# A change to a kernel

A Trainium2 kernel in Tile. Each change is traced through the code before it is run; then its result is given, and at the end why.

## The inputs

From the reference program:

~~~python
D_MODEL = 1024
BATCH = 1
SEQ = 512
DEPTH = 2
CTX_LEN = 256
GRID_W = 64
N_EVEN = (DEPTH + 1) // 2
N_ODD = DEPTH // 2
EPS = 1e-6
MLA_HEADS = 8
QK_NOPE = 64
QK_ROPE = 32
QK_HEAD = QK_NOPE + QK_ROPE
V_HEAD = 64
Q_LORA = 384
KV_LORA = 256
ROPE_BASE = 10000.0
Q_BLOCK = 128
FNET_GROUPS = 4
FNET_GROUP_W = 128
FNET_W = FNET_GROUPS * FNET_GROUP_W
CONF_GROUPS = 4
CONF_W = 512
CONF_WIDTH = 31
SC_W = 512
SC_WIDTH = 3
D_FF = -(-8 * D_MODEL // (3 * 256)) * 256
EVEN_KV_END = Q_LORA + KV_LORA + QK_ROPE
EVEN_IN = EVEN_KV_END + FNET_W
EVEN_MIX = MLA_HEADS * V_HEAD + FNET_W
ODD_IN = 2 * CONF_W + 3 * SC_W
ODD_MIX = CONF_W + SC_W
kernel_name = 'hybrid_mla_fnet_conformer_shortconv_dit'
_drawn_inputs = setup_inputs
def setup_inputs(seed: int = 0) -> dict:
    key = jax.random.key(seed)
    keys = iter(jax.random.split(key, 40))
    def normal(shape, scale):
        return jax.random.normal(next(keys), shape, jnp.float32) * scale
    def gain(shape):
        return 1.0 + 0.05 * jax.random.normal(next(keys), shape, jnp.float32)
    E, O, L, D = N_EVEN, N_ODD, DEPTH, D_MODEL
    return {
        'x': normal((BATCH, SEQ, D), 1.0),
        'c': normal((BATCH, D), 1.0),
        'ctx': normal((BATCH, CTX_LEN, D), 1.0),
        'c_ctx': normal((D,), 1.0),
        'ada_w': normal((L, D, 6 * D), 0.5 * D ** -0.5),
        'ada_b': normal((L, 6 * D), 0.02),
        'norm1_g': gain((L, D)),
        'norm2_g': gain((L, D)),
        'ffn_w1': normal((L, D, D_FF), D ** -0.5),
        'ffn_w3': normal((L, D, D_FF), D ** -0.5),
        'ffn_w2': normal((L, D_FF, D), D_FF ** -0.5),
        'a_w_in': normal((E, D, EVEN_IN), D ** -0.5),
        'a_q_ln_g': gain((E, Q_LORA)),
        'a_kv_ln_g': gain((E, KV_LORA)),
        'a_w_uq': normal((E, Q_LORA, MLA_HEADS, QK_HEAD), Q_LORA ** -0.5),
        'a_w_uk': normal((E, KV_LORA, MLA_HEADS, QK_NOPE), KV_LORA ** -0.5),
        'a_w_uv': normal((E, KV_LORA, MLA_HEADS, V_HEAD), KV_LORA ** -0.5),
        'a_q_norm_g': gain((E, QK_HEAD)),
        'a_k_norm_g': gain((E, QK_HEAD)),
        'a_w_out': normal((E, EVEN_MIX, D), EVEN_MIX ** -0.5),
        'b_w_in': normal((O, D, ODD_IN), D ** -0.5),
        'b_conf_dw': normal((O, CONF_WIDTH, CONF_W), CONF_WIDTH ** -0.5),
        'b_conf_dw_b': normal((O, CONF_W), 0.02),
        'b_conf_ln_g': gain((O, CONF_W)),
        'b_conf_ln_b': normal((O, CONF_W), 0.02),
        'b_sc_dw': normal((O, SC_WIDTH, SC_W), SC_WIDTH ** -0.5),
        'b_w_out': normal((O, ODD_MIX, D), ODD_MIX ** -0.5),
    }
def setup_inputs(seed=0):
    import zlib
    import numpy as np
    out = dict(_drawn_inputs(seed))
    spreads = {}
    factors = {'ctx': 7.054,
     'c_ctx': 2.785,
     'a_q_ln_g': 8.0,
     'a_kv_ln_g': 8.0,
     'a_w_uq': 3.09,
     'a_w_uk': 3.393,
     'a_q_norm_g': 8.0,
     'a_k_norm_g': 8.0,
     'b_conf_dw_b': 8.0,
     'b_conf_ln_g': 49.45,
     'b_conf_ln_b': 122.67,
     'norm2_g': 5.574}
    for name, (base, spread) in spreads.items():
        noise = np.random.default_rng([zlib.crc32(name.encode()), seed]).standard_normal(out[name].shape)
        drawn = base * np.exp(spread * noise) if base else spread * noise
        out[name] = jnp.asarray(drawn.astype(out[name].dtype))
    for name, factor in factors.items():
        out[name] = (out[name] * factor).astype(out[name].dtype)
    return out
~~~

## The kernel

This version passes the check below. Parts that the changes do not touch are left out, as marked.

~~~python
from contextlib import ExitStack
import numpy as np
import concourse.bass as bass
import concourse.tile as tile
from concourse import mybir
from concourse._compat import with_exitstack
F32 = mybir.dt.float32
F32R = mybir.dt.float32r
BF16 = mybir.dt.bfloat16
AF = mybir.ActivationFunctionType
ALU = mybir.AluOpType
AX = mybir.AxisListType
PSUM = bass.MemoryType.PSUM
P = 128
D = 1024
KT = 8
S = 512
HS = 256
CT = 256
NK = CT + S
NH = 8
DH = 96
# ... lines 23 to 42 stand in the diff
    ("ada_b", 96), ("norm1", 16), ("norm2", 16), ("qln", 3), ("kvln", 2), ("qg", 1), ("kg", 1),
    ("dw", 124), ("dwb", 4), ("lng", 4), ("lnb", 4), ("scdw", 12),
):
    _VEC[_n] = (_off, _w)
    _off += _w
NVEC = _off
@with_exitstack
# ... lines 50 to 56 stand in the diff
    const = ctx.enter_context(tc.tile_pool(name="const", bufs=1))
    units = ctx.enter_context(tc.tile_pool(name="units", bufs=3))
    big = ctx.enter_context(tc.tile_pool(name="big", bufs=1))
    tmp = ctx.enter_context(tc.tile_pool(name="tmp", bufs=4))
    sm = ctx.enter_context(tc.tile_pool(name="sm", bufs=4))
    pp = ctx.enter_context(tc.tile_pool(name="pp", bufs=8, space=PSUM))
    uid = [0]
    def nm(base):
        uid[0] += 1
        return f"{base}_{uid[0]}"
    def ps(shape=(P, S)):
        return pp.tile([P, S], F32, tag="ps", name=nm("ps"))
    def t2k(n=S):
        return tmp.tile([P, n], F32, tag="t", bufs=TB, name=nm("t"))
    def slot(i, shape, dt=F32):
        return big.tile(shape, dt, tag=f"S{i}", name=nm(f"s{i}"))
    def f32(ap):
        return ap.bitcast(F32)
# ... lines 75 to 84 stand in the diff
    def raw_unit(src, n):
        raw = units.tile([P, D], F32, tag="wraw", bufs=RB, name=nm("wraw"))
        nc.sync.dma_start(raw[:, :n], src)
        return raw
    def mm3(o, wh, wl, ah, al, start, stop):
        T.matmul(o, wh, ah, start=start, stop=False)
        T.matmul(o, wh, al, start=False, stop=False)
        T.matmul(o, wl, ah, start=False, stop=stop)
    ones = const.tile([P, P], F32, name="ones")
    V.memset(ones, 1.0)
    sel = const.tile([P, 2], F32, name="sel")
    V.memset(sel, 0.0)
# ... lines 97 to 100 left out
    scb = const.tile([P, D], F32, name="scb")
    crow = units.tile([P, D], F32, tag="ada", bufs=AB, name="crow")
    nc.sync.dma_start(crow[0:1, :], cc[0:1, :])
    A.activation(crow[0:1, :], crow[0:1, :], AF.Silu)
    X = [const.tile([P, S], F32, name=f"x{k}") for k in range(KT)]
    for k in range(KT):
        nc.sync.dma_start(X[k], xT[k])
# ... lines 108 to 114 left out
    def rsqrt_small(dst, src, n):
        G.tensor_tensor(dst, src, nhalf.to_broadcast([P, n]), ALU.pow)
    def ada_tile(dst, idx, src, scv, raw=None, pin=False):
        if raw is None:
            raw = units.tile([P, D], F32, tag="ada", bufs=AB, name=nm("ada"))
            nc.sync.dma_start(raw, src)
        i = V.tensor_tensor_reduce(raw, raw, scv, 1.0, vc("ada_b", idx), ALU.mult, ALU.add, accum_out=dst)
# ... lines 122 to 124 left out
        if c % 2 and (c < 16 or 24 <= c < 40):
            g = vc("norm1", l * 8 + c // 2) if c < 16 else vc("norm2", l * 8 + (c - 24) // 2)
            A.activation(dst, dst, AF.Identity, scale=g, bias=g)
    mods = {}
    def ada_jobs(l, key, base, n, pin=True):
        m = const.tile([P, n], F32, name=f"m_{l}_{key}")
        mods[l, key] = m
        return [lambda j=j: ada_tile(m[:, j:j + 1], l * 48 + base + j, ada[l * 48 + base + j], scb, pin=pin)
                for j in range(n)]
    def shift_col(m):
        return lambda k: m[:, 2 * k:2 * k + 1]
    def scale_col(m):
        return lambda k: m[:, 2 * k + 1:2 * k + 2]
    bg = []
    def pump(n):
        for _ in range(min(n, len(bg))):
            bg.pop(0)()
    def rstd_1(stat_mms, n, count):
        nt = n // P
        st = ps()
        for t in range(nt):
            stat_mms(st[:, 2 * t:2 * t + 2], t)
        ms = sm.tile([P, 4], F32, tag="ms", name=nm("ms"))
        V.tensor_scalar(ms[:, :nt], st[:, 0:2 * nt:2], 1.0 / count, EPS, ALU.mult, ALU.add)
        r = sm.tile([P, 4], F32, tag="r", name=nm("r"))
        rsqrt_small(r[:, :nt], ms[:, :nt], nt)
        return r
    def rstd_2(r, n):
        b = ps()
        for t in range(n // P):
            T.matmul(b[:, t * P:(t + 1) * P], r[:, t:t + 1].to_broadcast([P, P]), ident, start=True, stop=True)
        return b
    def acc_stats(acc):
        return lambda o, t: T.matmul(o, acc[:, t * P:(t + 1) * P], ones[:, 0:2], start=True, stop=True)
    def rb_copy(b, n):
# ... lines 160 to 169 stand in the diff
        hh = [slot(0, [P, 4, S], F32R), slot(1, [P, 4, S], F32R)]
        hl = [slot(2, [P, 4, S], F32R), slot(3, [P, 4, S], F32R)]
        return (lambda k, a=0, b=S: hh[k // 4][:, k % 4, a:b]), (lambda k, a=0, b=S: hl[k // 4][:, k % 4, a:b])
# ... lines 173 to 186 stand in the diff
            self.tiles(i, NK2, KT)
        def tiles(self, i, k0, k1):
# ... lines 189 to 195 stand in the diff
    def tick():
        for d in list(delayed):
            d[0] -= 1
            if d[0] <= 0:
                delayed.remove(d)
                d[1]()
    def flush():
        while delayed:
            tick()
    def residual(m, psum, gcol, a, b, sq):
        V.scalar_tensor_tensor(X[m][:, a:b], psum, gcol, X[m][:, a:b], ALU.mult, ALU.add)
        if sq is None:
            return
        if m == 0:
            accs[sq] = tmp.tile([P, S], F32, tag="acc", bufs=1, name=nm("acc"))
            A.activation(accs[sq][:, a:b], X[m][:, a:b], AF.Square)
        else:
            s = t2k()
            A.activation(s[:, a:b], X[m][:, a:b], AF.Square)
            V.tensor_add(accs[sq][:, a:b], accs[sq][:, a:b], s[:, a:b])
    cps = [ps(), ps()]
    for i in range(2):
        T.matmul(cps[i], ones[0:1, :], crow[0:1, i * S:(i + 1) * S], start=True, stop=True)
    wps = ps()
    def warm(n, src):
        for _ in range(n):
            T.matmul(wps[:, :P], ones, src[:, :P], start=True, stop=True)
    acc0 = tmp.tile([P, S], F32, tag="acc", bufs=1, name="acc0")
    for k in range(KT):
        q = acc0 if k == 0 else t2k()
        tc.keep_in_program_order(A.activation(q, X[k], AF.Square))
        if k > 0:
            warm(WU[0] if k < KT - 1 else WU[1], X[k])
            V.tensor_add(acc0, acc0, q)
    for i in range(2):
        tc.keep_in_program_order(A.copy(scb[:, i * S:(i + 1) * S], cps[i]))
    m0 = const.tile([P, 16], F32, name="m0")
    h_hi, h_lo = alloc_h()
    wkv = [slot(4 + i, [P, 4, 2, 256], F32R) for i in range(2)]
    wkr = slot("6a", [P, KT, 2, 32], F32R)
    sccb = slot("6b", [P, D])
    wfn = [slot(7 + i, [P, 2, 2, S], F32R) for i in range(4)]
    def wkvt(k, hl, i):
        return wkv[k // 4][:, k % 4, hl, i * P:(i + 1) * P] if i < 2 else wkr[:, k, hl, :]
    cqw = {}
    kv_ps, kr_ps, fn_ps = [], None, []
    for k in range(KT):
        apair = slot((11, 12, 13)[k % 3], [P, 2, D])
        for s in range(2):
            nc.sync.dma_start(apair[:, s, :], ada[2 * k + s])
        raw = units.tile([P, D], F32, tag="wraw", bufs=RB, name=nm("wraw"))
        nc.sync.dma_start(raw[:, :800], w_in0[k])
        parts = ((wkv[k // 4][:, k % 4], raw[:, :256]), (wkr[:, k], raw[:, 256:288]), (wfn[k // 2][:, k % 2], raw[:, 288:800]))
        def hi_parts():
            for d, r in parts:
                A.copy(d[:, 0, :], r)
        def lo_parts():
            for d, r in parts:
                (G if d is parts[1][0] else V).tensor_sub(d[:, 1, :], r, f32(d[:, 0, :]))
# ... lines 255 to 258 left out
        if k == 0:
            r0 = rstd_1(acc_stats(acc0), S, D)
            warm(WU[2], X[0])
            b = rstd_2(r0, S)
            warm(WU[3], X[1])
            kv_ps = [ps(), ps()]
            kr_ps = ps()
            fn_ps = [ps() for _ in range(4)]
# ... lines 267 to 269 left out
        norm_tile(X[k], b if k == 0 else rb0, scale_col(m0)(k), shift_col(m0)(k), h_hi(k), h_lo(k))
        if k in CQK:
            cqw[len(cqw)] = unit(w_cq[len(cqw)], D)
        if k == 0:
            lo_parts()
            rb0 = tmp.tile([P, S], F32, tag="acc", bufs=1, name="rb0")
            A.copy(rb0, b)
        st, sp = k == 0, k == KT - 1
        for i in range(2):
            mm3(kv_ps[i], wkvt(k, 0, i), wkvt(k, 1, i), h_hi(k), h_lo(k), st, sp)
        mm3(kr_ps[:32], wkvt(k, 0, 2), wkvt(k, 1, 2), h_hi(k), h_lo(k), st, sp)
        for i in range(4):
            c = slice(i * P, (i + 1) * P)
            mm3(fn_ps[i], wfn[k // 2][:, k % 2, 0, c], wfn[k // 2][:, k % 2, 1, c], h_hi(k), h_lo(k), st, sp)
    kr = const.tile([P, 6, 32], F32, name="kr")
    def kr_tok(p, t0, nt):
        kT = t2k()
        A.copy(kT[:32, :nt * P], p[:32, :nt * P])
        o = ps()
        def piece(t):
            T.transpose(o[:, t * 32:(t + 1) * 32], kT[:32, t * P:(t + 1) * P], ident[:32, :32])
# ... lines 291 to 297 left out
    s9, s10 = slot(9, [P, 2048], F32R), slot(10, [P, 2048], F32R)
    ckv_h, ckv_l = (t[:, :2 * NK].rearrange("p (i c) -> p i c", i=2) for t in (s9, s10))
    xf = slot(7, [P, 4, S])
    r_kv = sm.tile([P, 6], F32, tag="r_kv", bufs=1, name="r_kv")
    r_q = sm.tile([P, 4], F32, tag="r_q", bufs=1, name="r_q")
    def evac_lat(psums, n, hi, lo, gname, r_dst, count):
        sqt = []
        for i, p in enumerate(psums):
            q = t2k()
            A.activation(q[:, :n], p[:, :n], AF.Square)
# ... lines 308 to 312 left out
            A.activation(hi[i], p[:, :n], AF.Identity, scale=g)
            if lo is None:
                continue
            V.scalar_tensor_tensor(lo[i], p[:, :n], g, f32(hi[i]), ALU.mult, ALU.subtract)
        nt = n // P
        st = ps()
        def piece(t, i):
            T.matmul(st[:, 2 * t:2 * t + 2], sqt[i][:, t * P:(t + 1) * P], ones[:, 0:2],
                     start=(i == 0), stop=(i == len(sqt) - 1))
            if t == nt - 1 and i == len(sqt) - 1:
                ms = sm.tile([P, 4], F32, tag="ms", name=nm("ms"))
# ... lines 324 to 329 left out
    for i in range(4):
        A.copy(xf[:, i, :], fn_ps[i])
# ... lines 332 to 346 left out
    def weave(main, *fillers):
        n = len(main)
        done = [0] * len(fillers)
        for i, m in enumerate(main):
            m()
            for j, f in enumerate(fillers):
# ... lines 353 to 357 left out
    A.activation(sccb, sccb, AF.Silu)
    cx = slot(13, [P, KT, CT])
# ... lines 360 to 362 left out
    def ctx_ada(k, s):
        def f():
# ... lines 365 to 367 left out
            if s == 0:
                cst["a"] = slot((11, 12, None, 14, 2, 3, 2, 3)[k], [P, 2, D])
# ... lines 370 to 372 left out
    def ctx_sq(k):
        def f():
            if k == 0:
                cst["acc"] = tmp.tile([P, S], F32, tag="acc", bufs=1, name="cacc")
                A.activation(cst["acc"][:, :CT], cx[:, 0, :], AF.Square)
            else:
                q = t2k()
                A.activation(q[:, :CT], cx[:, k, :], AF.Square)
                V.tensor_add(cst["acc"][:, :CT], cst["acc"][:, :CT], q[:, :CT])
        return f
    def ctx_s1():
        cst["dg"] = rstd_1(acc_stats(cst["acc"][:, :CT]), CT, D)
    def ctx_s2():
        cst["rb"] = rb_copy(rstd_2(cst["dg"], CT), CT)
    def ctx_h(k):
        def f():
            if k == 0:
                cst["h"] = [slot(i, [P, KT, CT], F32R) for i in (2, 3)]
            hh, hl = cst["h"]
            norm_tile(cx[:, k, :], cst["rb"], scale_col(cm)(k), shift_col(cm)(k), hh[:, k, :], hl[:, k, :])
        return f
    cq_ps = []
    def cq_unit(i):
        def f():
            wh, wl = cqw.get(i) or unit(w_cq[i], D)
            p = ps()
            for k in range(KT):
                c = slice(k * P, (k + 1) * P)
                mm3(p, wh[:, c], wl[:, c], h_hi(k), h_lo(k), k == 0, k == KT - 1)
# ... lines 402 to 405 left out
    ada_c = [ctx_ada(k, s) for k in range(KT) for s in range(2)]
    csq = [ctx_sq(k) for k in range(KT)]
    cjobs = csq[:4] + ada_c[:4] + csq[4:] + ada_c[4:8] + [ctx_s1] + ada_c[8:12] + [ctx_s2] + ada_c[12:]
    cjobs += [ctx_h(k) for k in range(KT)]
# ... lines 410 to 413 left out
    s14 = slot(14, [P, 3, S])
    cq_t = [s14[:, i, :] for i in range(3)]
    def out_proj(w_src, nk, hi, lo, gcol, sq, nxt=None):
        ust = {}
        pm = 8 // nk
        def step(m, a, b, k0=0, k1=nk):
            def f():
                if m // pm not in ust:
                    ust[m // pm] = unit(w_src[m // pm], D)
                wh, wl = ust[m // pm]
                if ("p", m) not in ust:
                    ust["p", m] = ps()
                p = ust["p", m][:, a:b]
                for k in range(k0, k1):
                    c = slice(((m % pm) * nk + k) * P, ((m % pm) * nk + k + 1) * P)
                    mm3(p, wh[:, c], wl[:, c], hi(k, a, b), lo(k, a, b), k == 0, k == nk - 1)
                if k1 == nk:
                    residual(m, p, gcol[:, m:m + 1], a, b, sq)
            return f
        if nxt is None:
# ... lines 434 to 436 left out
        steps = early + [step(m, 0, S, nk - 1 if m < len(early) else 0) for m in range(h)] + [step(m, 0, HS) for m in range(h, 8)]
        tail = [step(m, HS, S) for m in range(h, 8)]
        tail.insert(a2, lambda: nxt.s2(0))
        tail.insert(a1, lambda: nxt.s1(0))
        return steps + tail + [lambda: nxt.s3(0)]
    yf_h = slot(11, [P, 4, S], F32R)
    yf_l = slot(12, [P, 4, S], F32R)
    fst = {}
    def f_load():
        fst["cs"] = slot(8, [P, 4, 512])
# ... lines 447 to 517 left out
    def kv_a(t):
        def f():
            tc_ = slice(t * P, (t + 1) * P)
            ukh, ukl = kst["uk"]
            kp = ps()
            for i in range(2):
                c = slice(i * S, (i + 1) * S)
                mm3(kp, ckv_h[:, i, tc_], ckv_l[:, i, tc_], ukh[:, c], ukl[:, c], i == 0, i == 1)
            rc = r_kv[:, t:t + 1]
            q = t2k()
            A.activation(q, kp, AF.Square, scale=rc)
            ss = sm.tile([P, NH], F32, tag="ss", name=nm("ss"))
            V.reduce_sum(ss, q.rearrange("p (h c) -> p h c", c=64), axis=AX.X)
            V.tensor_scalar(ss, ss, krs[:, t:t + 1], 1.0 / DH, ALU.add, ALU.mult)
            rh = sm.tile([P, NH], F32, tag="rh", name=nm("rh"))
# ... lines 533 to 535 left out
    def kv_v(t):
        def f():
            tc_ = slice(t * P, (t + 1) * P)
            uvh, uvl = kst["uv"]
            rc = r_kv[:, t:t + 1]
            vp = ps()
            for i in range(2):
                c = slice(i * S, (i + 1) * S)
                mm3(vp, ckv_h[:, i, tc_], ckv_l[:, i, tc_], uvh[:, c], uvl[:, c], i == 0, i == 1)
            A.activation(vh[t], vp.rearrange("p (h c) -> p h c", c=64), AF.Identity, scale=rc)
        return f
    def kv_b(t):
        def f():
            kp, rh = kst[t]
            rs = sm.tile([P, NH], F32, tag="rs", name=nm("rs"))
            V.tensor_scalar(rs, rh, r_kv[:, t:t + 1], None, ALU.mult)
            if ktok[t // 2] is None:
                ktok[t // 2] = slot((1, 0, 3)[t // 2], [P, 2, NH, DH])
# ... lines 554 to 560 left out
    def q_load():
        u = slot(1, [P, 2, 768])
        nc.sync.dma_start(u, w_uq[0:2].rearrange("i p c -> p i c"))
        kst["uq"] = [u[:, 0, :], u[:, 1, :], raw_unit(w_uq[2], 768)]
    def q_a(t):
        def f():
            uq = kst["uq"]
            tc_ = slice(t * P, (t + 1) * P)
            ss = sm.tile([P, NH], F32, tag="ss", name=nm("ss"))
            qps = []
            for hf in range(2):
                p = ps()
                c = slice(hf * 384, (hf + 1) * 384)
                for i in range(3):
                    T.matmul(p[:, :384], cq_t[i][:, tc_], uq[i][:, c], start=(i == 0), stop=(i == 2))
                qps.append(p)
                q = t2k()
                A.activation(q[:, :384], p[:, :384], AF.Square, scale=r_q[:, t:t + 1])
                V.reduce_sum(ss[:, hf * 4:hf * 4 + 4], q[:, :384].rearrange("p (h c) -> p h c", c=DH), axis=AX.X)
            V.tensor_scalar(ss, ss, 1.0 / DH, EPS, ALU.mult, ALU.add)
            rh = sm.tile([P, NH], F32, tag="rh", name=nm("rh"))
# ... lines 582 to 584 left out
    def q_b(t):
        def f():
            qps, rh = kst["q", t]
            rs = sm.tile([P, NH], F32, tag="rs", name=nm("rs"))
            V.tensor_scalar(rs, rh, r_q[:, t:t + 1], None, ALU.mult)
            if qtok[t // 2] is None:
                qtok[t // 2] = slot((7, 8)[t // 2], [P, 2, NH, DH])
            qd = qtok[t // 2][:, t % 2]
            for hf in range(2):
                V.tensor_mul(qd[:, hf * 4:hf * 4 + 4, :], qps[hf][:, :384].rearrange("p (h c) -> p h c", c=DH),
                             rs[:, hf * 4:hf * 4 + 4].unsqueeze(2).to_broadcast([P, 4, DH]))
            q1t, q2t = tabs["q"]
            r2 = t2k()
# ... lines 598 to 606 left out
    def ctx_proj():
        hc_h, hc_l = cst["h"]
        kvc_ps = [ps(), ps()]
        krc_ps = ps()
        for i in range(2):
            for k in range(KT):
                mm3(kvc_ps[i][:, :CT], wkvt(k, 0, i), wkvt(k, 1, i),
                    hc_h[:, k, :], hc_l[:, k, :], k == 0, k == KT - 1)
        for k in range(KT):
            mm3(krc_ps[:32, :CT], wkvt(k, 0, 2), wkvt(k, 1, 2), hc_h[:, k, :], hc_l[:, k, :], k == 0, k == KT - 1)
# ... lines 617 to 628 left out
    A.copy(identr, ident)
    def a_alloc():
        for i in (2, 13):
            kt = slot(i, [P, 2048], F32R)
            kTt.append(kt[:, :2 * NK].rearrange("p (s c) -> p s c", s=2))
            if i == 2:
                ost["nmx"] = kt[:, 2 * NK:2 * NK + 388].rearrange("p (t c) -> p t c", t=4)
                G.memset(f32(ost["nmx"]), 0.0)
            G.memset(f32(kTt[-1][96:97, 0, :]), 1.0)
        ost["qT"] = slot(14, [P, 2, 2, S], F32R)
        p5 = slot(5, [P, 2, D])
        ost["pb"] = [None, p5[:, 0], None, p5[:, 1], None, slot("6b", [P, D])]
    ost = {}
    def tr_evac(dst, o, n, p, g):
        A.activation(dst[0:96, 0, o:o + n], p[:96, :n], AF.Identity, scale=g)
        V.scalar_tensor_tensor(dst[0:96, 1, o:o + n], p[:96, :n], g, f32(dst[0:96, 0, o:o + n]),
                               ALU.mult, ALU.subtract)
    def a_trq(h):
        def f():
            qT = ost["qT"][:, h % 2]
            p = ps()
            for t in range(4):
                T.transpose(p[:96, t * P:(t + 1) * P], qtok[t // 2][:, t % 2, h, :], ident)
            tr_evac(qT, 0, S, p, vc("qg")[:96])
        return f
    def a_trk(h, a, n):
        def f():
            p = ps()
            for t in range(n):
                T.transpose(p[:96, t * P:(t + 1) * P], ktok[(a + t) // 2][:, (a + t) % 2, h, :], ident)
# ... lines 659 to 662 left out
    def a_max(h, tp):
        def f():
            kT, qT = kTt[h % 2], ost["qT"][:, h % 2]
            if tp == 0:
                ost["mx", h] = sm.tile([P, 8], F32, tag="mx", name=nm("mx"))
            mx = ost["mx", h]
            pb = ps()
            for s in range(2):
                t = tp * 2 + s
                p = ps()
                T.matmul(p, qT[:96, 0, t * P:(t + 1) * P], kT[:96, 0, 0:S], start=True, stop=True)
                T.matmul(pb[:, s * 256:(s + 1) * 256], qT[:96, 0, t * P:(t + 1) * P], kT[:96, 0, S:NK],
                         start=True, stop=True)
                V.reduce_max(mx[:, t:t + 1], p, axis=AX.X)
            V.reduce_max(mx[:, 4 + 2 * tp:6 + 2 * tp], pb.rearrange("p (s c) -> p s c", c=256), axis=AX.X)
# ... lines 678 to 681 left out
    def a_row(h):
        def f():
            qT = ost["qT"][:, h % 2]
            p = ps()
            for t in range(4):
                T.matmul(p[:97, t * P:(t + 1) * P], ost["nmx"][:, t, :], identr, start=True, stop=True)
            A.copy(qT[96:97, 0, :], p[96:97, :])
        return f
    def a_score(h, tp):
        def f():
            kT, qT = kTt[h % 2], ost["qT"][:, h % 2]
            raw = ost["pb"][(3 * h + tp) % 6]
            if raw is None:
                raw = units.tile([P, D], F32, tag="wraw", bufs=RB, name=nm("praw"))
            for s in range(2):
                t = tp * 2 + s
                c = slice(t * P, (t + 1) * P)
                p = ps()
                T.matmul(p, kT[:97, 0, c], qT[:97, 0, :], start=True, stop=False)
                T.matmul(p, kT[:96, 0, c], qT[:96, 1, :], start=False, stop=False)
                T.matmul(p, kT[:96, 1, c], qT[:96, 0, :], start=False, stop=True)
                A.activation(raw[:, s * S:(s + 1) * S], p, AF.Exp, scale=float(DH) ** -0.5)
            ost["p", h, tp] = raw
        return f
    def a_av(j, tp):
        def f():
            if tp == 0:
                ost["o", j], ost["su", j] = ps(), ps()
            p, su = ost["o", j], ost["su", j]
            for s in range(2):
                t = tp * 2 + s
                for x in range(2):
                    T.matmul(p[64 * x:64 * x + 64, :], vh[t][:, 2 * j + x, :], ost["p", 2 * j + x, tp][:, s * S:(s + 1) * S],
                             start=(t == 0), stop=(t == 5))
            for s in range(2):
                for x in range(2):
                    g = 32 * (2 * x + s)
                    T.matmul(su[g:g + 32, :], ones[:, 0:32], ost["p", 2 * j + x, tp][:, s * S:(s + 1) * S],
                             start=(tp == 0), stop=(tp == 2), tile_position=(0, g))
            if tp == 2:
                ost["sr", j] = t2k()
                A.copy(ost["sr", j], su)
                ost["or"] = t2k()
                A.copy(ost["or"], p)
        return f
    def a_nrm(j, i):
        def f():
            if i == 0:
                st = ps()
                for t in range(4):
                    T.matmul(st[:, 2 * t:2 * t + 2], ost["sr", j][:, t * P:(t + 1) * P], sel, start=True, stop=True)
                r = sm.tile([P, 8], F32, tag="rs", name=nm("rs"))
                V.reciprocal(r, st[:, 0:8])
                ost["r"] = r
            elif i == 1:
                ost["rb"] = ps()
                for t in range(4):
                    for x in range(2):
                        T.matmul(ost["rb"][64 * x:64 * x + 64, t * P:(t + 1) * P],
                                 ost["r"][:, 2 * t + x:2 * t + x + 1].to_broadcast([P, 64]), ident, start=True, stop=True)
            else:
                if j % 2 == 0:
                    o_t.append(slot((9, 10)[j // 2], [P, 2, 2, S], F32R))
                d = o_t[j // 2][:, j % 2]
                V.tensor_mul(ost["or"], ost["or"], ost["rb"])
                split(d[:, 0, :], d[:, 1, :], ost["or"])
# ... lines 748 to 754 left out
    for h in range(NH):
        made = {f"s{i}": a_score(h, i) for i in range(3)}
        if h + 1 < NH:
            made.update(m0=a_max(h + 1, 0), m1=a_max(h + 1, 1), row=a_row(h + 1))
        if h + 2 < NH:
            made.update(tq=a_trq(h + 2), tk=a_trk(h + 2, 2, 4), tc=a_trk(h + 2, 0, 2))
        j = h // 2
        made.update({f"v{i}": a_av(j, i) for i in range(3)})
        if j > 0:
            made.update({f"p{i}": a_av(j - 1, i) for i in range(3)})
            made.update({f"n{i}": a_nrm(j - 1, i) for i in range(3)})
        asteps += [made[x] for x in (EVEN_ORDER, ODD_ORDER)[h % 2].split() if x in made]
    g1s = ada_jobs(0, "g1", 16, 8)
# ... lines 768 to 780 stand in the diff
            raw = raw_unit(src, D)
            u = slot(i, [P, 2, D], F32R)
            split(u[:, 0, :], u[:, 1, :], raw)
            head.append((u[:, 0, :], u[:, 1, :]))
        return head
    oout = out_proj(w_out0, 8, mix(0), mix(1), mods[0, "g1"], "n2_0", n2_0)
    end = {f"p{i}": a_av(NH // 2 - 1, i) for i in range(3)}
    end.update({f"n{i}": a_nrm(NH // 2 - 1, i) for i in range(3)})
    last, pos = [], 0
    for x in END_ORDER.split():
        if x == "O":
            last.append(oout[pos])
            pos += 1
        else:
            last.append(end[x])
    weave(last, (g1s + s2s)[SA1:])
# ... lines 797 to 799 left out
    def proj(srcs, nrm, done, first=3, lo_eng=None, head=()):
        hh, hl = nrm.h
        n = len(srcs)
        head = list(head)
        head += [unit(s, D, lo_eng) for s in srcs[len(head):first]]
        pss = [ps() for _ in range(first)]
        def mm(u, k, a, b):
            c = slice(k * P, (k + 1) * P)
            wh, wl = head[u]
            mm3(pss[u][:, a:b], wh[:, c], wl[:, c], hh(k, a, b), hl(k, a, b), k == 0, k == KT - 1)
        for k in range(KT):
            for u in range(first):
                mm(u, k, 0, HS)
            if k == PH[0]:
                nrm.s1(1)
            if k == PH[1]:
                nrm.s2(1)
                nrm.s3(1)
        for u in range(first):
            for k in range(KT):
                mm(u, k, HS, S)
            done(u, pss[u])
        for i in range(first, n):
            wh, wl = unit(srcs[i], D, lo_eng)
            p = ps()
            for k in range(KT):
# ... lines 826 to 834 stand in the diff
                s = t2k()
                A.activation(s, p, AF.Silu)
                held[f] = s
# ... lines 838 to 871 stand in the diff
    bg.extend(ada_jobs(0, "g2", 40, 8))
    bg.extend(ada_jobs(1, "s1", 0, 16))
    bg.extend(ada_jobs(1, "g1", 16, 8))
    bg.extend(ada_jobs(1, "s2", 24, 16))
    bg.extend(ada_jobs(1, "g2", 40, 8))
    n1_1 = ffn(0, n2_0, head0, "n1_1",
               lambda: Norm("n1_1", mods[1, "s1"]))
    cbuf = slot(12, [P, 2, 1028])
    sc_h = slot(13, [P, 4, S], F32R)
    sc_l = slot(14, [P, 4, S], F32R)
    cf = {}
    st1 = {}
# ... lines 884 to 896 left out
    def conv_jobs(j, cp):
        acc = ps()
        both = slot(8 + j, [P, 2, S])
# ... lines 900 to 903 left out
        def first():
            A.activation(acc, cp[:, 0:S], AF.Identity, scale=vec[:, o:o + 1], bias=vc("dwb", j))
        def tap(dst, src, w):
            V.scalar_tensor_tensor(dst, cp[:, w:w + S], vec[:, o + w:o + w + 1], src, ALU.mult, ALU.add)
        def gtap(w):
            d = part if w == nd else cbuf[:, w % 2, 516:516 + S]
            A.activation(d, cp[:, w:w + S], AF.Identity, scale=vec[:, o + w:o + w + 1])
            if w > nd:
                G.tensor_add(part, part, d)
# ... lines 913 to 926 left out
    def ln(j):
        acc = st1["acc", j]
        p = ps()
        T.matmul(p, ones, acc, start=True, stop=True)
        V.scalar_tensor_tensor(acc, p, -1.0 / P, acc, ALU.mult, ALU.add)
        q = t2k()
        A.activation(q, acc, AF.Square)
        def s1():
            dg = rstd_1(acc_stats(q), S, P)
            later(1, lambda: s2(dg))
        def s2(dg):
            V.tensor_mul(acc, acc, rstd_2(dg, S))
            y = t2k()
            A.activation(y, acc, AF.Silu, scale=vc("lng", j), bias=vc("lnb", j))
            cf[j] = slot((4, 5, "6a", 7)[j], [P, 2, S], F32R)
            split(cf[j][:, 0, :], cf[j][:, 1, :], y)
        later(1, s1)
    order = [(x, int(g[1])) for g in MIX_ORDER.split() for x in ("ga" if g[0] == "G" else "cxb")]
    uidx = {"a": 0, "g": 4, "b": 8, "c": 12, "x": 16}
    def done1(i, p):
        kind, j = order[i]
        if kind == "g":
            s = t2k()
            A.activation(s, p, AF.Sigmoid)
            st1["g"] = s
        elif kind == "a":
            cp = slot((4, 5, "6a", 7)[j], [P, 542])
            G.memset(cp[:, 0:15], 0.0)
            G.memset(cp[:, 527:542], 0.0)
            V.tensor_mul(cp[:, 15:527], p, st1["g"])
            cq_.append(conv_jobs(j, cp))
        elif kind == "c":
            s = t2k()
            A.copy(s, p)
            st1["c"] = s
        elif kind == "x":
            u = cbuf[:, 0, 0:514]
            G.memset(u[:, 0:1], 0.0)
            G.memset(u[:, 513:514], 0.0)
            V.tensor_mul(u[:, 1:513], p, st1["c"])
            o = _VEC["scdw"][0] + 3 * j
            y = t2k()
            A.activation(y, u[:, 0:512], AF.Identity, scale=vec[:, o:o + 1])
# ... lines 970 to 972 left out
        else:
            y = t2k()
            V.tensor_mul(y, p, st1["y"])
            split(sc_h[:, j, :], sc_l[:, j, :], y)
        cpump(PU)
        gpump(GU)
        tick()
    proj([w_in1[uidx[k] + j] for k, j in order], n1_1, done1, lo_eng=G)
    g1b = mods[1, "g1"]
    for f in out_proj(w_out1[1], 4, lambda k, a, b: sc_h[:, k, a:b], lambda k, a, b: sc_l[:, k, a:b], g1b, None):
        f()
        cpump(PU)
        gpump(GU)
# ... lines 986 to 992 stand in the diff
    ffn(1, n2_1, head1)
def _consts():
    t = np.arange(S)
    inv = (np.float32(10000.0) ** (-np.arange(8, dtype=np.float32) / np.float32(8))).astype(np.float32)
    ang = np.concatenate([(t // 64).astype(np.float32)[:, None] * inv, (t % 64).astype(np.float32)[:, None] * inv], -1)
    rope = np.concatenate([np.cos(ang), np.sin(ang)], -1).astype(np.float32)
    rope = rope.reshape(4, P, 32).transpose(1, 0, 2)
    i = np.arange(P)
    a = 2 * np.pi * np.outer(i, i) / P
    d128 = (np.concatenate([np.cos(a), np.sin(a)], 1) / np.sqrt(P)).astype(np.float32)
    a = 2 * np.pi * (np.outer(np.arange(S), np.arange(257)) % S) / S
    dft = (np.concatenate([np.cos(a), np.sin(a[:, 1:256])], 1) / np.sqrt(S)).astype(np.float32)
    return rope, d128, dft.reshape(4, P, 512).transpose(1, 0, 2), np.eye(P, dtype=np.float32)
def _unit_cols(w, m):
    k, n = w.shape
    return w.reshape(k // P, P, n // m, m).transpose(2, 1, 0, 3).reshape(n // m, P, (k // P) * m)
def kernel(**inputs):
    import concourse.bacc as _bacc
    from concourse.bass_utils import run_bass_kernel_spmd as _run
    v = {k: np.asarray(a) for k, a in inputs.items()}
    def cols(a):
        return a.reshape(-1, P).T
# ... lines 1015 to 1018 left out
        ordr += [base + 16 + i for i in range(8)]
    ada = v["ada_w"].reshape(2, D, 48, P).transpose(0, 2, 3, 1)[:, ordr].reshape(96, P, D)
    ada_b = v["ada_b"].reshape(2, 48, P)[:, ordr].reshape(96, P).T
    one = np.ones(32, np.float32)
    dw = v["b_conf_dw"][0].reshape(31, 4, P).transpose(2, 1, 0).reshape(P, 124)
    scdw = v["b_sc_dw"][0].reshape(3, 4, P).transpose(2, 1, 0).reshape(P, 12)
    def gcol(a):
        return np.concatenate([a[:64], one, one])[:, None]
    vecs = np.concatenate([
        ada_b, cols(v["norm1_g"]), cols(v["norm2_g"]), cols(v["a_q_ln_g"]), cols(v["a_kv_ln_g"]),
        gcol(v["a_q_norm_g"][0]), gcol(v["a_k_norm_g"][0]), dw, cols(v["b_conf_dw_b"]), cols(v["b_conf_ln_g"]),
        cols(v["b_conf_ln_b"]), scdw], 1)
    rope, d128, dft, ident = _consts()
# ... lines 1032 to 1037 stand in the diff
        "cc": np.stack([v["c"][0], v["c_ctx"]]),
        "ada": ada,
        "vecs": vecs,
        "rows": np.concatenate([v["a_q_norm_g"], v["a_k_norm_g"]], 1),
        "rope": rope, "ident": ident, "dft128": d128, "dft": dft,
        "w_in0": wi[:, 384:].reshape(8, P, 800),
        "w_cq": _unit_cols(wi[:, :384], P),
        "w_uq": v["a_w_uq"][0].reshape(3, P, 768),
        "w_uk": v["a_w_uk"][0].reshape(2, P, 512).transpose(1, 0, 2).reshape(P, 1024),
        "w_uv": v["a_w_uv"][0].reshape(2, P, 512).transpose(1, 0, 2).reshape(P, 1024),
# ... lines 1048 to 1058 stand in the diff
        feed[f"in_{name}"] = a
        args.append(nc.dram_tensor(f"in_{name}", a.shape, mybir.dt.from_np(a.dtype), kind="ExternalInput").ap())
    args.append(nc.dram_tensor("out_0", (8, P, S), F32, kind="ExternalOutput").ap())
    with tile.TileContext(nc) as tc:
        tile_dit(tc, *args)
    r = _run(nc, [feed], core_ids=[0])
    got = np.asarray(r.results[0]["out_0"])
    return np.ascontiguousarray(got.reshape(D, S).T)[None]
~~~

## The check

Each version is built for the chip and then run in the instruction-level simulator with its race detector on. The run must end, and the outputs must be finite and agree with the reference within bounds. A version can fail by a data race, a semaphore race, a deadlock, NaN or inf, wrong values, a read of memory that it has not written, or a refusal by the build. The simulator fills memory that was never written with NaN and refuses most reads of bytes that still belong to an earlier tile. Tile gives a tile its slot at its first write; tiles of one tag take their slots in the order in which the code first writes them, while other ready work may be reordered; a deadlock over slots is found when the kernel is built.

## Change 1, to the kernel above

~~~diff
--- before.py
+++ after.py
@@ -23,20 +23,23 @@
 FF = 22
 EPS = 1e-6
 NPIN = 1
+NF = 5
 WU = (2, 0, 8, 9)
 DR, CQK = 7, (4, 6, 7)
 GT, GU = (3, 4, 7, 5), 4
 OH = {8: (5, 1, 2), 4: (2, 1, 2)}
-FH = (5, 14)
 PH = (2, 3)
-HU, NF, NK2 = (14, 13, 8), 5, 5
+HU, NK2 = (14, 13, 8), 5
 EVEN_ORDER = "m0 p1 p2 s0 m1 s1 s2 n0 tk row n1 n2 tq tc"
 ODD_ORDER = "s0 s1 m0 s2 m1 v0 row tk tc tq"
 END_ORDER = "p1 p2 O n0 O n1 n2 O O O"
 OA = 4
 MIX_ORDER = "G0 G3 G2 C0 G1 C2 C3 C1"
 SA0, SA1, SC, PU, RB, TB, AB = 1, 20, 15, 6, 3, 5, 2
-W2CHUNKS = ((0, 8), (8, 8), (16, 6))
+SEGS = ((0, 8), (8, 7), (15, 7))
+NPL = 3
+UB = 5
+TS = 3
 _VEC = {}
 _off = 0
 for _n, _w in (
@@ -50,7 +53,7 @@
 def tile_dit(
     ctx: ExitStack, tc: tile.TileContext,
     xT, ctxT, cc, ada, vecs, rows, rope, ident_in, dft128, dft,
-    w_in0, w_cq, w_uq, w_uk, w_uv, w_out0, w_in1, w_out1, w1, w3, w2, out,
+    w_in0, w_cq, w_uq, w_uk, w_uv, w_out0, w_in1, w_out1, w1, w3, w13, w2, out,
 ):
     nc = tc.nc
     V, A, G, T = nc.vector, nc.scalar, nc.gpsimd, nc.tensor
@@ -75,10 +78,12 @@
     def split(hi, lo, src, eng=None):
         A.copy(hi, src)
         (eng or V).tensor_sub(lo, src, f32(hi))
+    def hilo():
+        return (units.tile([P, D], F32R, tag="whi", bufs=UB, name=nm("whi")),
+                units.tile([P, D], F32R, tag="wlo", bufs=UB, name=nm("wlo")))
     def unit(src, n, lo_eng=None, parts=P):
         raw = units.tile([P, D], F32, tag="wraw", bufs=RB, name=nm("wraw"))
-        hi = units.tile([P, D], F32R, tag="whi", name=nm("whi"))
-        lo = units.tile([P, D], F32R, tag="wlo", name=nm("wlo"))
+        hi, lo = hilo()
         nc.sync.dma_start(raw[:, :n], src)
         split(hi[:, :n], lo[:, :n], raw[:, :n], lo_eng)
         return hi, lo
@@ -160,10 +165,14 @@
         rb = tmp.tile([P, HS], F32, tag="rb", bufs=2, name=nm("rb"))
         A.copy(rb[:, :n], b[:, :n])
         return rb
-    def norm_tile(xk, rb, gp, sh, hi, lo):
+    def norm_tile(xk, rb, gp, sh, hi, lo, full=None):
         n = xk.shape[-1]
         t = t2k()
         V.scalar_tensor_tensor(t[:, :n], xk, gp, rb, ALU.mult, ALU.mult)
+        if full is not None:
+            A.activation(full, t[:, :n], AF.Identity, bias=sh)
+            split(hi, lo, full)
+            return
         A.activation(hi, t[:, :n], AF.Identity, bias=sh)
         V.scalar_tensor_tensor(lo, t[:, :n], sh, f32(hi), ALU.add, ALU.subtract)
     def alloc_h():
@@ -173,14 +182,16 @@
     accs = {}
     HALF = ((0, HS), (HS, S))
     class Norm:
-        def __init__(self, sq, m):
-            self.sq, self.m, self.dg, self.h = sq, m, {}, None
+        def __init__(self, sq, m, full=None):
+            self.sq, self.m, self.dg, self.h, self.full, self.fslots = sq, m, {}, None, None, full
         def s1(self, i):
             a, b = HALF[i]
             self.dg[i] = rstd_1(acc_stats(accs[self.sq][:, a:b]), HS, D)
         def s2(self, i):
             if self.h is None:
                 self.h = alloc_h()
+                if self.fslots is not None:
+                    self.full = [slot(i, [P, 4, S]) for i in self.fslots]
             self.rb = rb_copy(rstd_2(self.dg[i], HS), HS)
             self.tiles(i, 0, NK2)
         def s3(self, i):
@@ -189,7 +200,8 @@
             hh, hl = self.h
             a, b = HALF[i]
             for k in range(k0, k1):
-                norm_tile(X[k][:, a:b], self.rb, scale_col(self.m)(k), shift_col(self.m)(k), hh(k, a, b), hl(k, a, b))
+                full = None if self.full is None else self.full[k // 4][:, k % 4, a:b]
+                norm_tile(X[k][:, a:b], self.rb, scale_col(self.m)(k), shift_col(self.m)(k), hh(k, a, b), hl(k, a, b), full)
     delayed = []
     def later(n, fn):
         delayed.append([n, fn])
@@ -768,13 +780,13 @@
     s2s = ada_jobs(0, "s2", 24, 16)
     weave(pre, (g1s + s2s)[:SA0])
     weave(asteps, (g1s + s2s)[SA0:SA1])
-    n2_0 = Norm("n2_0", mods[0, "s2"])
+    n2_0 = Norm("n2_0", mods[0, "s2"], (5, 7))
     def mix(i):
         def f(k, a, b):
             return (yf_h, yf_l)[i][:, k, a:b] if k < 4 else o_t[(k - 4) // 2][:, k % 2, i, a:b]
         return f
     def ffn_srcs(l):
-        return [w[l, f] for f in range(FF) for w in (w1, w3)]
+        return [w[l, f] for f in range(NPL) for w in (w1, w3)]
     def head_units(l):
         head = []
         for i, src in zip(HU, ffn_srcs(l)):
@@ -826,9 +838,33 @@
                 c = slice(k * P, (k + 1) * P)
                 mm3(p, wh[:, c], wl[:, c], hh(k), hl(k), k == 0, k == KT - 1)
             done(i, p)
+    TSL = ((9, 10, 11, 12), (11, 12, 5, 7))
+    GSL = ((4, 6, 5, 7), (4, 6, 9, 10))
+    def winograd_forms(l, nrm):
+        lo4, hi4 = nrm.full
+        left, right = slice(0, HS), slice(HS, S)
+        V.tensor_sub(lo4[:, :, left], lo4[:, :, right], lo4[:, :, left])
+        V.tensor_sub(lo4[:, :, right], hi4[:, :, right], lo4[:, :, right])
+        V.tensor_sub(hi4[:, :, right], hi4[:, :, right], lo4[:, :, left])
+        V.tensor_sub(hi4[:, :, left], hi4[:, :, left], hi4[:, :, right])
+        th = [slot(i, [P, 4, S], F32R) for i in TSL[l][:2]]
+        tl = [slot(i, [P, 4, S], F32R) for i in TSL[l][2:]]
+        for x in (1, 0):
+            for c in (right, left):
+                split(th[x][:, :, c], tl[x][:, :, c], nrm.full[x][:, :, c])
+        return th, tl
     def ffn(l, nrm, head, sq_next=None, make_next=None):
         gt = {}
         held = {}
+        njob = [0]
+        def gslot(f):
+            i = next(f - a for a, n in SEGS if a <= f < a + n)
+            if GSL[l][i // 2] == 6:
+                gt[f] = slot(("6a", "6b")[i % 2], [P, 2, S], F32R)
+            elif i % 2 == 0:
+                d = slot(GSL[l][i // 2], [P, 2, 2, S], F32R)
+                gt[f], gt[f + 1] = d[:, 0], d[:, 1]
+            return gt[f]
         def done(i, p):
             f = i // 2
             if i % 2 == 0:
@@ -838,34 +874,106 @@
                 return
             g = t2k()
             V.tensor_mul(g, p, held.pop(f))
-            if f in (4, 5):
-                gt[f] = slot(("6a", "6b")[f % 2], [P, 2, S], F32R)
-            elif f % 2 == 0:
-                d = slot(4 + f // 2, [P, 2, 2, S], F32R)
-                gt[f], gt[f + 1] = d[:, 0], d[:, 1]
-            split(gt[f][:, 0, :], gt[f][:, 1, :], g)
-            pump(2)
+            d = gslot(f)
+            split(d[:, 0, :], d[:, 1, :], g)
         proj(ffn_srcs(l), nrm, done, NF, head=head)
+        hh, hl = nrm.h
+        th, tl = winograd_forms(l, nrm)
+        left, right = (0, HS), (HS, S)
+        def h_op(x, half):
+            return lambda kk: (hh(4 * x + kk, *half), hl(4 * x + kk, *half))
+        def t_op(x, half):
+            return lambda kk: (th[x][:, kk, half[0]:half[1]], tl[x][:, kk, half[0]:half[1]])
+        def prep(f):
+            raw = slot((13, 14)[njob[0] % 2], [P, 4, S])
+            njob[0] += 1
+            nc.sync.dma_start(raw, w13[l, f - NPL].rearrange("p (q c) -> p q c", q=4))
+            a11, a12, a22, a21 = (raw[:, q, :] for q in range(4))
+            s13 = units.tile([P, D], F32, tag="wraw", bufs=RB, name=nm("s13"))
+            s24 = units.tile([P, D], F32, tag="wraw", bufs=RB, name=nm("s24"))
+            G.tensor_add(s13[:, :S], a21, a22)
+            G.tensor_sub(s13[:, S:], a11, a21)
+            V.tensor_sub(s24[:, :S], s13[:, :S], a11)
+            V.tensor_sub(s24[:, S:], a12, s24[:, :S])
+            u24, ua, u13 = hilo(), hilo(), hilo()
+            u22 = slot(8, [P, 2, S], F32R)
+            split(*ua, raw[:, 0:2, :].rearrange("p q c -> p (q c)"))
+            split(*u24, s24)
+            split(*u13, s13)
+            split(u22[:, 0, :], u22[:, 1, :], a22)
+            def w(u, o):
+                return lambda kk: tuple(x[:, o + kk * P:o + (kk + 1) * P] for x in u)
+            return {"a11": w(ua, 0), "a12": w(ua, S), "s1": w(u13, 0), "s3": w(u13, S), "s2": w(u24, 0), "s4": w(u24, S),
+                    "a22": w((u22[:, 0, :], u22[:, 1, :]), 0)}
+        def prod(o, wf, bf, start):
+            for kk in range(4):
+                wh, wl = wf(kk)
+                bh, bl = bf(kk)
+                for i, (w, b) in enumerate(((wh, bh), (wh, bl), (wl, bh))):
+                    T.matmul(o, w, b, start=start and kk == 0 and i == 0, stop=kk == 3 and i == 2, skip_group_check=True)
+        def phase_a(f):
+            w = prep(f)
+            b1, b2, b3 = ps(), ps(), ps()
+            m6, c11, m7, m5 = b1[:, :HS], b1[:, HS:], b2[:, :HS], b3[:, :HS]
+            prod(m6, w["s2"], t_op(1, right), True)
+            prod(c11, w["a11"], h_op(0, left), True)
+            q, c = t2k(), t2k()
+            A.copy(q[:, HS:], c11)
+            V.tensor_add(q[:, :HS], q[:, HS:], m6)
+            prod(m7, w["s3"], t_op(0, right), True)
+            V.tensor_add(c[:, HS:], q[:, :HS], m7)
+            prod(m5, w["s1"], t_op(0, left), True)
+            V.tensor_add(c[:, HS:], c[:, HS:], m5)
+            def phase_b():
+                prod(c11, w["a12"], h_op(1, left), False)
+                prod(m7, w["a22"], t_op(1, left), False)
+                V.tensor_add(c[:, :HS], q[:, :HS], m7)
+                prod(m5, w["s4"], h_op(1, right), False)
+                V.tensor_add(q[:, HS:], q[:, :HS], m5)
+                A.activation(q[:, :HS], c11, AF.Silu)
+                A.activation(q[:, HS:], q[:, HS:], AF.Silu)
+                V.tensor_mul(c, c, q)
+                d = gslot(f)
+                split(d[:, 0, :], d[:, 1, :], c)
+            return phase_b
         g2 = mods[l, "g2"]
-        for mt in range(KT):
-            chunks = [unit(w2[l, mt, :, a:a + n, :], n * P) for a, n in W2CHUNKS]
-            p = ps()
-            nxt = None
-            if mt == KT - 1 and make_next is not None:
+        nxt = None
+        for a, n in SEGS:
+            pend = None
+            for f in range(max(a, NPL), a + n):
+                b = phase_a(f)
+                if pend is not None:
+                    pend()
+                pend = b
+            pend()
+            last = a + n == FF
+            wu = {}
+            def down(mt, c0, c1, p):
+                if mt not in wu:
+                    wu[mt] = unit(w2[l, mt, :, a:a + n, :], n * P)
+                wh, wl = wu[mt]
+                for kk in range(n):
+                    c = slice(kk * P, (kk + 1) * P)
+                    mm3(p[:, c0:c1], wh[:, c], wl[:, c], gt[a + kk][:, 0, c0:c1], gt[a + kk][:, 1, c0:c1], kk == 0, kk == n - 1)
+                residual(mt, p[:, c0:c1], g2[:, mt:mt + 1], c0, c1, sq_next if last else None)
+                if last and sq_next is None:
+                    nc.sync.dma_start(out[mt, :, c0:c1], X[mt][:, c0:c1])
+            split_from = KT if not last else KT - 1 if make_next is None else KT - TS
+            for mt in range(split_from):
+                down(mt, 0, S, ps())
+                pump(3)
+            if split_from == KT:
+                continue
+            if make_next is not None:
                 pump(len(bg))
                 nxt = make_next()
-            for hf, (a, b) in enumerate(((0, S),) if mt < KT - 1 else HALF):
-                for ci, ((wh, wl), (k0, n)) in enumerate(zip(chunks, W2CHUNKS)):
-                    for kk in range(n):
-                        f = k0 + kk
-                        c = slice(kk * P, (kk + 1) * P)
-                        mm3(p[:, a:b], wh[:, c], wl[:, c], gt[f][:, 0, a:b], gt[f][:, 1, a:b], f == 0, f == FF - 1)
-                        if nxt is not None and hf == 1 and f in FH:
-                            (nxt.s1, nxt.s2)[FH.index(f)](0)
-                residual(mt, p[:, a:b], g2[:, mt:mt + 1], a, b, sq_next)
-                if sq_next is None:
-                    nc.sync.dma_start(out[mt, :, a:b], X[mt][:, a:b])
-            pump(2)
+            pss = {mt: ps() for mt in range(split_from, KT)}
+            for mt in range(split_from, KT):
+                down(mt, 0, HS, pss[mt])
+            for i, mt in enumerate(range(split_from, KT)):
+                down(mt, HS, S, pss[mt])
+                if nxt is not None and i < 2:
+                    (nxt.s1, nxt.s2)[i](0)
         if nxt is not None:
             nxt.s3(0)
         return nxt
@@ -986,7 +1094,7 @@
         tick()
     cpump(200)
     flush()
-    n2_1 = Norm("n2_1", mods[1, "s2"])
+    n2_1 = Norm("n2_1", mods[1, "s2"], (9, 10))
     head1 = head_units(1)
     for f in out_proj(w_out1[0], 4, lambda k, a, b: cf[k][:, 0, a:b], lambda k, a, b: cf[k][:, 1, a:b], g1b, "n2_1", n2_1):
         f()
@@ -1032,6 +1140,7 @@
     wi = v["a_w_in"][0]
     def out_units(w):
         return w.reshape(2, 4, P, 4, 2, P).transpose(0, 3, 2, 4, 1, 5).reshape(2, 4, P, D)
+    w1, w3 = (np.stack([_unit_cols(v[k][l], P) for l in range(2)]) for k in ("ffn_w1", "ffn_w3"))
     arrays = {
         "xT": v["x"][0].T.reshape(8, P, S),
         "ctxT": v["ctx"][0].T.reshape(8, P, CT).transpose(1, 0, 2),
@@ -1048,11 +1157,11 @@
         "w_out0": _unit_cols(np.concatenate([v["a_w_out"][0][512:], v["a_w_out"][0][:512]]), P),
         "w_in1": _unit_cols(v["b_w_in"][0], P),
         "w_out1": out_units(v["b_w_out"][0]),
-        "w1": np.stack([_unit_cols(v["ffn_w1"][l], P) for l in range(2)]),
-        "w3": np.stack([_unit_cols(v["ffn_w3"][l], P) for l in range(2)]),
+        "w1": w1[:, :NPL], "w3": w3[:, :NPL],
+        "w13": np.concatenate([w1[:, NPL:], w3[:, NPL:, :, 512:], w3[:, NPL:, :, :512]], 3),
         "w2": np.stack([_unit_cols(v["ffn_w2"][l], P).reshape(8, P, FF, P) for l in range(2)]),
     }
-    nc = _bacc.Bacc("TRN2", target_bir_lowering=False, num_devices=1)
+    nc = _bacc.Bacc("TRN2", target_bir_lowering=False, num_devices=1, dynamic_dma_scratch_size=1024)
     feed, args = {}, []
     for name, a in arrays.items():
         a = np.ascontiguousarray(a)
~~~

### Trace

1. Hunks in order.
 - Constants: NF moves, `W2CHUNKS` and `FH` go, `SEGS`, `NPL=3`, `UB=5`, `TS=3` arrive.
 - Signature: `w13` is added.
 - `hilo()`: tags whi/wlo go from the pool's 3 slots to 5.
 - `norm_tile` and `Norm`: optional `full` copy of h, in slots 5,7 (layer 0) or 9,10 (layer 1).
 - `ffn_srcs`: only 3 values of f remain for `proj`.
 - `winograd_forms`, `TSL`, `GSL`: slots 9-12, or 11,12,5,7; gate slots 4, 6a/6b, 5,7 or 9,10.
 - `ffn`: `gslot`, `prep` (slots 13, 14, 8; tags wraw, whi, wlo), `prod`, `phase_a`/`phase_b` (three banks each, two "t" tiles), then a down projection per segment. `pump(2)` leaves `done`; `pump(3)` follows each early `down`.
 - Host: `w13` layout, trimmed `w1`/`w3`, `dynamic_dma_scratch_size=1024`.

2. Host layout against `prep`. `w13` is w1's 1024 columns (K-blocks 0-3, then 4-7), w3's upper 512, then w3's lower 512, which makes 2048 per partition, viewed as four 512s. `a11, a12, a22, a21` names them in that order. It has 19 entries; `f - NPL` runs 0 to 18. Indices agree.

3. Is the algebra right? With lo4 = (B11, B12) and hi4 = (B21, B22), the four subtractions give: lo left T1 = B12-B11; lo right T3 = B22-B12, made before hi right changes; hi right T2 = B22-T1; hi left B21-T2, which is minus T4.
 `s13` holds S1 = A21+A22 and S3 = A11-A21; `s24` holds S2 = S1-A11 and S4 = A12-S2.
 q left = M1+M6 and c right = that + M7 + M5, which is C22. In phase_b m7 gains A22·(B21-T2), so c left = C21. m5 gains S4·B22, so q right = C12. c11 gains A12·B21. Then c = (C21,C22) times Silu of (C11,C12). The identity holds.

4. Do the written-bits survive? In b1, m6 starts and finishes; c11 then starts with `start=True`, clearing the bank's bits while keeping data, as the Trainium skill's PSUM page states. m6 is only read afterwards, so nothing is lost. c11's own bits stay set, and `prod(c11, w["a12"], ..., False)` adds. m7 and m5 are alone in b2 and b3. The same bank is issued in code order on TensorE, and the partial-sum reads are synchronised. Two phases in flight take 6 of 8 banks.

5. Can the slots deadlock? whi first writes per f are ua, u24, u13. At f=4, ua and u24 of f=3 are held until `pend()`, and u13 of f=3 is free after its m5 product: 2 held, 2 new, and u13 gets the fifth or the freed one. `u22` in slot 8 is read in phase_b(f), while the next one is written in code before that. Its write waits, but phase_a(f+1) never reads u22(f+1), so phase_b(f) can go on and free the slot. The "t" tag holds 4 live tiles of 5. No cycle appears.

6. Do the big slots collide? In layer 0 `full` sits in 5 and 7. `done` for f = 0,1,2 uses slot 4 and 6a only. Slot 5 is next wanted at f=4, after `winograd_forms` has read `full`. Slots 9-12 hold o_t and yf until the out projection ends, then th/tl. Layer 1 uses 9,10 for `full` and later gates, and 11,12,5,7 for th/tl after cf and the conv buffers are done. With segment 1 (a=8, n=7), i=6 also sets `gt[15]` to an unused half; segment 2 resets `gt[15]` at i=0. All clear.

7. The removed pump. Which job writes `mods[0, "g2"]`, and when? `bg.extend(ada_jobs(0, "g2", 40, 8))` queues eight jobs, each writing one column `m[:, j:j + 1]` through `accum_out=dst`. They are the first eight appended; nothing writes those columns except a popped job. Jobs pop only in `pump`.
 Before the change `done` ended with `pump(2)`, so 22 gates popped up to 44 jobs before the first residual. After it, `done` ends with `split(d[:, 0, :], d[:, 1, :], g)`.

8. Is there any other pump before the first residual of `ffn(0, ...)`? Walked in order:
 - `proj(ffn_srcs(l), nrm, done, NF, head=head)`: heads, matmuls, `nrm.s1(1)`, `nrm.s2(1)`, `nrm.s3(1)`, `done`. Its printed body has no pump.
 - `winograd_forms`: subtractions and splits only.
 - Segment 0: f = 3..7, `phase_a(f)`, `pend()`. `prep`, `prod` and `phase_b` contain no pump.
 - Then `for mt in range(split_from)` with split_from = 8, as `last` is False: `down(mt, 0, S, ps())` stands before `pump(3)`.

9. First trip, mt=0: `down` ends in `residual(mt, p[:, c0:c1], g2[:, mt:mt + 1], ...)`, that is `V.scalar_tensor_tensor(X[0], psum, g2[:, 0:1], X[0], ...)`. At this point bg still holds all 56 jobs, and column 0 of `m_0_g2` has no writer. The tile itself has no first write yet. Only afterwards does `pump(3)` write columns 0, 1, 2.
 Trip mt=1 reads column 1, written by then. Trip mt=7 comes after 21 pops, so column 7 is written. Only column 0 of segment 0 is read early.
 Could Tile move the writer ahead? Dependencies follow trace order, so a write traced after a read must follow it. Could the left-out lines 797-799 pump? They stand before `bg.extend`, so they cannot pop these jobs. The read stays uncovered.

10. Remaining places. `pump(len(bg))` before `make_next()` covers layer 1's mods; by then 24+24 jobs are popped from segments 0 and 1 and 5 trips more finish the rest. `mods[1,"g2"]` is complete before `ffn(1)`. The last segment of layer 0 does all left halves before `nxt.s1(0)`, so the squares it reads are written. The GpSimd operations in `prep` touch SBUF only. The space total cannot be formed, since pool contents are partly left out; the Trainium skill gives a 16 KiB descriptor scratch that this change reduces to 1024, and the printed DMAs go out on `nc.sync`, which has no such ring.

11. Weighing. The algebra, the bits and the slots close. The one fault is certain on every schedule: the gate column for mt=0 in layer 0 is consumed before its queued job is traced. Its memory has never been written, so the forecast is a refused or NaN-filled read of unwritten memory at the first `residual` of segment 0, ahead of any output comparison. NaN in the output would be its consequence, and a refusal by the build its less likely form.

Verdict before the run: it reads memory that it has not written, or goes out of bounds (chance of passing: 5 in 100).

### Result

The version read memory that it had not written, or went out of bounds.

~~~text
RuntimeError: Attempt to read data for sbuf tensor m_0_g2_2687 (id: 340) accessed memory that's uninitialized
~~~

## Trying a fix

Step 9 found this: the tensor `m_0_g2` of the message is `mods[0, "g2"]`, whose column 0 the first `down(mt, 0, S, ps())` of segment 0 reads before any `pump`. The number 2687 is the message's own suffix. The queued writer must be traced before that read.

~~~diff
--- before.py
+++ after.py
@@ -961,6 +961,6 @@
             split_from = KT if not last else KT - 1 if make_next is None else KT - TS
             for mt in range(split_from):
+                pump(3)
                 down(mt, 0, S, ps())
-                pump(3)
             if split_from == KT:
                 continue
~~~

With `pump(3)` first, trip mt has 3(mt+1) jobs popped, so gate column mt is written before `residual` reads it, through mt=7. The 56 jobs still finish by `pump(len(bg))`, and layer 1 finds `bg` empty. The "ada" tiles take no PSUM bank and their count is unchanged. The main risk is a race or wrong values later in the new products, which the first fault would have hidden. Chance of passing: 88 in 100.

The patched version passed the check.

The run confirms that column 0 of the gate is now written before segment 0's first `residual`, and no second fault showed in the simulator; the patched version was not run on a chip. The patch cures the fault and keeps the whole change: three jobs are traced ahead of each early `down` instead of behind it. A `pump(1)` before segment 0's `down` loop, with the loop left as it was, would also trace the writer of column 0 before its reader (not run).

## Why change 1 failed

A queued writer exists for the dependency tracking only once `pump` has popped it, so each column has to be popped before the code traces its reader. In the passing kernel the `pump(2)` at the end of `done` gave that order: 22 gates popped up to 44 jobs, the eight g2 jobs first, ahead of the first residual.

By the code alone, a chip would be harmed too: Tile orders by traced accesses, so nothing makes the write precede the read, and X[0] would be updated with whatever the column held (not run).

The trace in hindsight. Steps 7 to 9 decided it: they followed the writer of `mods[0, "g2"]` to `pump` and found none before mt=0.

Steps 5 and 6 are thin: the slot argument for `u22` does not say how work on ScalarE and VectorE passes the waiting write, and the "All clear" leans on left-out lines for conv and attention slots. The patched version, differing only in where `pump(3)` stands, passes, which settles the doubts on slots and space, and those on algebra and written-bits for the simulator only.

To carry over. When a change removes or moves the calls that drain a queue of deferred writers, count the pops made before the first read of each queued result, including trip zero of the loop where the new call stands after the read.
